# A change to a kernel

A Trainium2 kernel in raw Bass. Each change is traced through the code before it is run; then its result is given, and at the end why.

## The inputs

From the reference program:

~~~python
D_MODEL = 1024
BATCH = 1
SEQ = 1024
DEPTH = 1
CHUNK = 64
RNN_WIDTH = 1024
RNN_HEADS = 8
RNN_HEAD_DIM = RNN_WIDTH // RNN_HEADS
CONV_WIDTH = 4
LRU_C = 8.0
SGU_WIDTH = 1024
SGU_GROUPS = 8
SGU_GROUP_DIM = SGU_WIDTH // SGU_GROUPS
SGU_BLOCK = 2 * CHUNK
D_FF = 3 * D_MODEL
FFN_CONV_WIDTH = 3
N_BRANCHES = 2
N_MOD = 6
EPS = 1e-6
IN_COLS = 2 * RNN_WIDTH + 2 * SGU_WIDTH + N_BRANCHES * D_MODEL
kernel_name = "hybrid_rglru_sgu_convffn_block"
_drawn_inputs = setup_inputs
def setup_inputs(seed: int = 0) -> dict:
    key = jax.random.key(seed)
    ks = jax.random.split(key, 26)
    def nrm(k, shape, scale):
        return jax.random.normal(k, shape, jnp.float32) * scale
    a_c = jax.random.uniform(ks[12], (DEPTH, RNN_WIDTH), jnp.float32, 0.9, 0.999)
    s = a_c ** (1.0 / LRU_C)
    lru_lambda = jnp.log(s) - jnp.log1p(-s)
    return {
        "x": nrm(ks[0], (BATCH, SEQ, D_MODEL), 1.0),
        "c": nrm(ks[1], (BATCH, D_MODEL), 1.0),
        "w_ada": nrm(ks[2], (DEPTH, D_MODEL, N_MOD * D_MODEL), D_MODEL ** -0.5),
        "b_ada": nrm(ks[3], (DEPTH, N_MOD * D_MODEL), 0.02),
        "norm_mix_g": 1.0 + nrm(ks[4], (DEPTH, D_MODEL), 0.05),
        "w_in": nrm(ks[5], (DEPTH, D_MODEL, IN_COLS), D_MODEL ** -0.5),
        "rnn_conv_w": nrm(ks[6], (DEPTH, CONV_WIDTH, RNN_WIDTH), CONV_WIDTH ** -0.5),
        "rnn_conv_b": nrm(ks[7], (DEPTH, RNN_WIDTH), 0.02),
        "lru_w_a": nrm(ks[8], (DEPTH, RNN_HEADS, RNN_HEAD_DIM, RNN_HEAD_DIM), RNN_HEAD_DIM ** -0.5),
        "lru_b_a": nrm(ks[9], (DEPTH, RNN_WIDTH), 0.02),
        "lru_w_x": nrm(ks[10], (DEPTH, RNN_HEADS, RNN_HEAD_DIM, RNN_HEAD_DIM), RNN_HEAD_DIM ** -0.5),
        "lru_b_x": nrm(ks[11], (DEPTH, RNN_WIDTH), 0.02),
        "lru_lambda": lru_lambda,
        "sgu_ln_g": 1.0 + nrm(ks[13], (DEPTH, SGU_WIDTH), 0.05),
        "sgu_ln_b": nrm(ks[14], (DEPTH, SGU_WIDTH), 0.02),
        "sgu_w_s": nrm(ks[15], (DEPTH, SGU_GROUPS, SGU_BLOCK, SGU_BLOCK), SGU_BLOCK ** -0.5),
        "sgu_b_s": 1.0 + nrm(ks[16], (DEPTH, SGU_GROUPS, SGU_BLOCK), 0.1),
        "w_branch_a": nrm(ks[17], (DEPTH, RNN_WIDTH, D_MODEL), RNN_WIDTH ** -0.5),
        "w_branch_b": nrm(ks[18], (DEPTH, SGU_WIDTH, D_MODEL), SGU_WIDTH ** -0.5),
        "w_out": nrm(ks[19], (DEPTH, D_MODEL, D_MODEL), D_MODEL ** -0.5),
        "norm_ffn_g": 1.0 + nrm(ks[20], (DEPTH, D_MODEL), 0.05),
        "w_up": nrm(ks[21], (DEPTH, D_MODEL, 2 * D_FF), D_MODEL ** -0.5),
        "ffn_conv_w": nrm(ks[22], (DEPTH, FFN_CONV_WIDTH, 2 * D_FF), FFN_CONV_WIDTH ** -0.5),
        "ffn_conv_b": nrm(ks[23], (DEPTH, 2 * D_FF), 0.02),
        "w_down": nrm(ks[24], (DEPTH, D_FF, D_MODEL), D_FF ** -0.5),
        "norm_final_g": 1.0 + nrm(ks[25], (D_MODEL,), 0.05),
    }
def setup_inputs(seed=0):
    import zlib
    import numpy as np
    out = dict(_drawn_inputs(seed))
    spreads = {}
    factors = {'lru_b_a': 38.301,
     'lru_b_x': 8.0,
     'sgu_ln_g': 6.996,
     'sgu_ln_b': 28.588,
     'ffn_conv_b': 6.072,
     'rnn_conv_b': 3.577,
     'sgu_b_s': 3.564,
     'norm_ffn_g': 2.725}
    for name, (base, spread) in spreads.items():
        noise = np.random.default_rng([zlib.crc32(name.encode()), seed]).standard_normal(out[name].shape)
        drawn = base * np.exp(spread * noise) if base else spread * noise
        out[name] = __import__('jax').numpy.asarray(drawn.astype(out[name].dtype))
    for name, factor in factors.items():
        out[name] = (out[name] * factor).astype(out[name].dtype)
    return out
~~~

## The kernel

This version passes the check below. Parts that the changes do not touch are left out, as marked.

~~~python
from contextlib import ExitStack
import concourse.bass as bass
from concourse import mybir
F32 = mybir.dt.float32
F32R = mybir.dt.float32r
ALU = mybir.AluOpType
ACT = mybir.ActivationFunctionType
AX = mybir.AxisListType.X
P = 128
HALF = 512
EPS = 1e-6
LRU_C = 8.0
def build(nc, a, out):
    _, S, D = a["x"].shape
    KT = D // P
    NB = S // P
# ... lines 17 to 19 left out
    assert S == 2 * HALF and KT == 8 and G == KT and FT % KT == 0 and a["lru_w_a"].shape[2] == P
# ... lines 21 to 54 left out
    with ExitStack() as ctx:
# ... lines 56 to 59 left out
        TILE = 4 * S
        OFF = {}
        at = BASE
        for name, size in (("H", 8 * 2 * TILE), ("Y", 8 * 2 * TILE), ("X", 8 * TILE),
                           ("WRAW", 2 * TILE), ("WSP", 4 * TILE), ("T", 4 * TILE), ("BD", 3 * KB),
# ... lines 65 to 68 left out
        def place(name, shape, dt, region, offset=0):
            return nc.alloc_sbuf_tensor_at(name, [P] + shape, dt, offset=OFF[region] + offset)
        QUAD = 8 * HALF * 4
        KH = KT // 2
        HALF_OP = KH * P * 4
        def quad(name, region, offset):
            return place(name, [2, KH, HALF], F32R, region, offset)
        yq = place("yq", [4, 2, KH, HALF], F32R, "Y")
        b11, b21, b22, b12 = (yq[:, i, :, :, :] for i in range(4))
        t1q, t2q, t3q = (quad(n, "H", i * QUAD) for i, n in enumerate(("t1q", "t2q", "t3q")))
        t4q = quad("t4q", "Y", 3 * QUAD)
        t1w, t2w, t3w = (place(n, [KH, HALF], F32, "H", i * QUAD + QUAD // 2) for i, n in enumerate(("t1w", "t2w", "t3w")))
        raw = [place(f"raw{i}", [KH, P], F32, r, o) for i, (r, o) in enumerate(
            [("WRAW", i * HALF_OP) for i in range(4)] + [("T", 0), ("T", HALF_OP)])]
        wop = [place(f"wop{i}", [2, KH, P], F32R, "WSP", 2 * i * HALF_OP) for i in range(4)]
        snap_p1 = place("snap_p1", [HALF], F32, "T", 3 * TILE)
        snap_p5 = place("snap_p5", [HALF], F32, "T", 3 * TILE + 4 * HALF)
        snap_u2 = place("snap_u2", [HALF], F32, "BD")
        snap_u2r = place("snap_u2r", [HALF], F32, "T", 2 * TILE)
        xtok = place("xtok", [NB, D], F32, "Y")
        ada_w = [place(f"ada_w{i}", [KT, HALF], F32, r, o * QUAD) for i, (r, o) in enumerate(
            [("H", 0), ("Y", 3), ("H", 1), ("Y", 2)])]
        x0T = place("x0T", [KT, S], F32, "H", 2 * QUAD)
        tn = place("tn", [KT, S], F32, "X")
        sq0 = place("sq0", [S], F32, "T", 1 * TILE)
        prow = place("prow", [4, P], F32, "T", 2 * TILE)
        diag0 = place("diag0", [NB, P], F32, "T", 3 * TILE)
        mod_row = place("mod_row", [HALF], F32, "T", 2 * TILE + 4 * HALF)
        rbc0 = place("rbc0", [S], F32, "T", 1 * TILE)
        part_acc = [place(f"part_acc{i}", [HALF], F32, r, o + i % 2 * 4 * HALF) for i, (r, o) in enumerate(
            [("WSP", 3 * TILE), ("WSP", 3 * TILE), ("T", 3 * TILE), ("T", 3 * TILE)])]
        xc_split = place("xc_split", [2, S], F32R, "X")
        xc = [place(f"xc{i}", [S], F32, "X", (3 - i) * TILE) for i in range(2)]
        gg = [place(f"gg{i}", [S], F32, "X", (4 + i) * TILE) for i in range(2)]
        th, m2 = (place(n, [S], F32, "X", (6 + i) * TILE) for i, n in enumerate(("th", "m2")))
        la_a = place("la_a", [S], F32, "H", 3 * QUAD)
        ti = [place(f"ti{i}", [S], F32, "H", 3 * QUAD + (1 + i) * TILE) for i in range(2)]
        bd_raw = place("bd_raw", [2, P], F32, "BD")
        bd_split = place("bd_split", [2, 2, P], F32R, "BD", 2 * P * 4)
        vv = place("vv", [KT, S], F32, "X")
        tg = [place(f"tg{i}", [S], F32, "T", (1 + i) * TILE) for i in range(2)]
        ws_raw = place("ws_raw", [G, P], F32, "T", 1 * TILE)
        vstage = place("vstage", [G, P], F32, "H", 3 * QUAD)
        sbias = place("sbias", [G, P], F32, "H", 3 * QUAD + TILE)
        vhat = place("vhat", [G, P], F32, "H", 3 * QUAD + 2 * TILE)
        wsT = place("wsT", [G, P], F32, "H", 3 * QUAD + 3 * TILE)
        ya_split = place("ya_split", [KT, 2, S], F32R, "H")
        ya_raw = [place("ya_raw0", [KH, S], F32, "H", 3 * QUAD), place("ya_raw1", [KH, S], F32, "Y")]
        yb_split = [place(f"yb_split{k}", [2, S], F32R, "Y", ((1 + k // 2) % 4) * QUAD + k % 2 * 2 * TILE) for k in range(KT)]
        merged_split = place("merged_split", [KT, 2, S], F32R, "H")
        xT = place("xT", [KT, S], F32, "X")
        mt = place("mt", [S], F32, "T", 3 * TILE)
        ada_ring = [[place("ada_ring0", [D], F32, "X", 6 * TILE), place("ada_ring1", [D], F32, "T", 3 * TILE)],
                    [place(f"ada_ring{2 + i}", [D], F32, "H", 3 * QUAD + i * TILE) for i in range(2)]]
        ada_acc = [place("ada_acc0", [D], F32, "X", 7 * TILE), place("ada_acc1", [D], F32, "H", 3 * QUAD + 2 * TILE)]
        n22, n12 = (place(n, [KH, HALF], F32, "H", (i + 1) * QUAD) for i, n in enumerate(("n22", "n12")))
        HID_AT = [("H", 3 * QUAD), ("H", 3 * QUAD + QUAD // 2), ("T", TILE), ("H", 0)]
        hid = [place(f"hid{i}", [2, S], F32R, r, o) for i, (r, o) in enumerate(HID_AT)]
        hidw = [place(f"hidw{i}", [2, S], F32, r, o) for i, (r, o) in enumerate(HID_AT)]
        part_b = [place(f"part_b{i}", [2, HALF], F32R, r, o) for i, (r, o) in enumerate(HID_AT)]
        part_t = [place(f"part_t{i}", [2, HALF], F32R, r, o) for i, (r, o) in enumerate(HID_AT)]
        raw_t = [place(f"raw_t{i}", [2, HALF], F32, r, o) for i, (r, o) in enumerate(HID_AT)]
        part_3 = [place(f"part_3{i}", [2, HALF], F32R, r, o + TILE) for i, (r, o) in enumerate(HID_AT)]
        DK = 2
        D_SIZE = 2 * DK * HALF * 4
        D_AT = [("Y", 0), ("Y", 1), ("H", 1), ("H", 2), ("H", 3), ("Y", 4), ("Y", 5),
                ("H", 4), ("H", 5), ("Y", 2), ("Y", 3), ("Y", 6), ("Y", 7), ("H", 6)]
        D_FREED = (1, 1, 2, 3, 3, 4, 4, 5, 5, 6, 6, 7, 7)
        dq = [place(f"dq{i}", [2, DK, HALF], F32, r, o * D_SIZE) for i, (r, o) in enumerate(D_AT)]
# ... lines 138 to 144 stand in the diff
        otok = place("otok", [NB, D], F32, "Y", 8 * TILE)
        coff = [0]
        def const(name, shape, dt=F32):
            n = 4
            for d in shape:
                n *= d
            t = place(name, shape, dt, "C", coff[0])
            coff[0] += (n + 31) // 32 * 32
            return t
        pc = const("pc", [4 * P])
        ident = const("ident", [P])
        ones = const("ones", [P])
        mod = const("mod", [6 * KT])
# ... lines 158 to 183 left out
        ps = [ctx.enter_context(nc.psum_tensor(f"ps{i}", [P, 2, HALF], F32)) for i in range(4)]
# ... lines 185 to 197 left out
        tn_ready, norm_hi, norm_lo, spilled = sem("tn_ready"), sem("norm_hi"), sem("norm_lo"), sem("spilled")
# ... lines 199 to 219 left out
        x2_ready, sq2_ready, q2_added = (sem(x) for x in ("x2_ready", "sq2_ready", "q2_added"))
        x2_half, sq2_half, q2_half = sem("x2_half"), sem("sq2_half"), sem("q2_half")
        half_done = sem("half_done")
        ss_ready, ss_root, diag_ready, rbc_ready, nt_ready = (
            sem(x) for x in ("ss_ready", "ss_root", "diag_ready", "rbc_ready", "nt_ready"))
        dsh_ready, t_made = sem("dsh_ready"), sem("t_made")
# ... lines 226 to 228 left out
        part_out = [sem(f"part_{n}_out") for n in ("b", "t", "3")]
        block_landed = [sem(f"block_landed{i}") for i in range(7)]
        tile_done, down_used, fin_ready, sqf_ready, qf_added = (
            sem(x) for x in ("tile_done", "down_used", "fin_ready", "sqf_ready", "qf_added"))
        o_psum, o_act, o_dve, stored = (sem(x) for x in ("o_psum", "o_act", "o_dve", "stored"))
        H = [slice(h * HALF, (h + 1) * HALF) for h in range(2)]
        HB = NB // 2
        SEQ = [("G", 0), ("G", 1)] + [("R", m) for m in range(KT)] + [("ZV", i) for i in range(4)]
        SEQ += [("G", g) for g in range(2, KT)] + [(kind, i) for kind in ("ZU", "A", "B", "O") for i in range(4)]
        NF = len(SEQ)
        SEQ += [("U", u) for u in range(FT)]
        NP = FT // 2 - 2
        CHUNKS = [(c, c + DK) for c in range(0, NP, DK)]
        SEQ += [("M", 0)] + [("D", (KT // 2) * c + i) for c in range(len(CHUNKS)) for i in range(KT // 2)] + [("L", 0)]
        PLAIN = 2
        LATE = (PLAIN + 1, PLAIN + 3)
        ND = KT + KT * len(CHUNKS)
        assert CHUNKS[-1][1] == NP
        AT = {item: pos for pos, item in enumerate(SEQ)}
        BANKS = [(ps[2], ps[1]), (ps[0], ps[3])]
        V_BLOCK = {AT["G", 2 + b] if b < 6 else AT["ZU", b - 6]: b for b in range(NB)}
        ADA_AT = {AT["A", 1]: 0, AT["A", 2]: 1, AT["B", 0]: 2, AT["B", 1]: 3}
        SUMS_AT = {AT["A", 2]: 0, AT["A", 3]: 1, AT["B", 1]: 2, AT["B", 3]: 3}
        def plain(item):
            return item[0] in "ABOML" or item == ("G", 0) or item[0] == "U" and item[1] < PLAIN
        def left_of(item):
            if item[0] in "ML":
                return [f"D{i}" for i in range(4)]
            if item == ("U", 0):
                return ("A11", "A21", "A12", "A22")
            if item == ("G", 0):
# ... lines 260 to 263 left out
        first_op, n_ops, used_at, slot_of, loads, s_slots, block_unit = {}, 0, {}, [], {}, {}, {}
# ... lines 265 to 267 left out
        for item in SEQ:
            first_op[item] = n_ops
# ... lines 270 to 282 left out
            for i, name in enumerate(names):
                slot_of.append(own[name])
                depth.append(CHUNKS[item[1] // (KT // 2)][1] - CHUNKS[item[1] // (KT // 2)][0] if item[0] == "D" else KH)
                if item[0] in "ML":
                    used_at[n_ops] = (tile_done, (KT if item[0] == "L" else 0) + (KT // 2 if i < 2 else KT))
                else:
                    n_used += 1
                    used_at[n_ops] = (used, n_used)
                if len(names) < 7 or name in ("S3", "A12", "A22"):
                    spare.append((own[name][0], n_ops))
                elif name == "S4":
                    spare += [(own["S2"][0], n_ops), (own["S4"][0], n_ops)]
                n_ops += 1
        NO = first_op["O", 0]
        NU = first_op["U", 0]
# ... lines 298 to 313 left out
        def prev_unit(pos, kind, back=1):
# ... lines 315 to 328 left out
        x_keep = nc.dram_tensor("x_keep", (P, KT, S), F32, kind="Internal").ap()
        ya_keep = nc.dram_tensor("ya_keep", (P, KT, S), F32, kind="Internal").ap()
        hid_keep = nc.dram_tensor("hid_keep", (P, 7, 2, FT // 2, HALF), F32, kind="Internal").ap()
        gate_keep = nc.dram_tensor("gate_keep", (P, 2 * KT, S), F32, kind="Internal").ap()
        block = ctx.enter_context(nc.Block())
        @block.sync
        def _(sp):
# ... lines 336 to 343 left out
            def load_modulation(p):
                c0 = (D if p in SCALE_PARTS else 0) + p // 2 * HALF
                for i, k in enumerate((slice(0, KH), slice(KH, KT))):
                    sp.dma_start(ada_w[p][:, k, :], w_ada[:, k, c0:c0 + HALF]).then_inc(ada_landed[p][i], 16)
            def weights(pos, start=0, stop=4):
                kind, u = item = SEQ[pos]
                for name, slot, freed_by in loads[item][start:stop]:
                    if freed_by is not None:
                        sp.wait_ge(f_lo, freed_by + 1)
                    if kind in "ML":
                        i = int(name[1])
                        src = w_down[:, 2 * NP + (2 if kind == "L" else 0) + i % 2, i // 2 * HALF:(i // 2 + 1) * HALF]
# ... lines 356 to 360 left out
                    else:
                        row, half = int(name[1]) - 1, int(name[2]) - 1
                        w, c0 = {"R": (w_in, row * D + u * P), "ZU": (w_in, 2 * D + (2 * u + row) * P),
                                 "ZV": (w_in, 3 * D + (2 * u + row) * P), "G": (w_in, 4 * D + (2 * (u if u > 1 else name[0] == "B") + row) * P),
                                 "A": (w_pa, (2 * u + row) * P), "B": (w_pb, (2 * u + row) * P),
                                 "O": (w_o, (2 * u + row) * P), "U": (w_up, (u + row * FT) * P)}[kind]
# ... lines 367 to 415 left out
            for pos in range(2, NF):
# ... lines 417 to 419 left out
                if g is not None:
# ... lines 421 to 423 left out
                if g is not None:
# ... lines 425 to 436 left out
                if m is not None and m + 1 < KT:
                    load_block_diag(m + 1)
                m = prev_unit(now, "R", 2)
                if m is not None:
# ... lines 441 to 472 left out
            def block_back(c, i):
# ... lines 474 to 477 left out
                elif n < len(dq):
                    sp.wait_ge(*used_at[first_op["U", FT - 1] + D_FREED[n] - 1])
# ... lines 480 to 485 left out
            for pos in range(NF, len(SEQ)):
                kind, u = SEQ[pos - 1]
                j = u // 2 - 1
                spilling = kind == "U" and 2 <= u < 2 * NP + 2
                weights(pos, 0, 2)
                if (kind, u) == ("U", PLAIN + 1):
# ... lines 492 to 494 left out
                if (kind, u) == ("U", FT - 1):
                    block_back(0, 0)
                weights(pos, 2, 3)
                if (kind, u) == ("U", FT - 1):
# ... lines 499 to 505 left out
                elif spilling:
                    part_to_dram(j, "t1")
                    if u > PLAIN:
                        part_to_dram(j, "t3")
                if kind == "U" and u % 2 and u < 2 * NP:
                    part_to_dram(j + 1, "b11")
                if (kind, u) == ("U", FT - 1):
# ... lines 513 to 523 left out
        def _(pool):
# ... lines 525 to 529 left out
            def weight_sums(item, parts=(0, 1)):
# ... lines 531 to 533 left out
                if 0 in parts:
                    if at["S1"][1] is not None:
# ... lines 536 to 541 left out
                    nc.gpsimd.tensor_tensor(a21, a11, a21, ALU.subtract).then_inc(s_made, 1)
                if 1 in parts:
                    pool.wait_ge(f_lo, n0 + 1)
                    pool.wait_ge(s_made, made + 2)
                    nc.gpsimd.tensor_tensor(a11, s1, a11, ALU.subtract).then_inc(s_made, 1)
# ... lines 547 to 549 left out
                    nc.gpsimd.tensor_tensor(s1, a12, a11, ALU.subtract).then_inc(s_made, 1)
            for pos in range(2, AT["A", 0]):
                weight_sums(SEQ[pos])
                m = prev_unit(pos, "R", 2)
                if m is not None:
# ... lines 555 to 560 left out
            for pos in range(NF + PLAIN, len(SEQ) - 1):
# ... lines 562 to 573 left out
        def _(pe):
            PRODUCTS = ((0, 0), (0, 1), (1, 0))
            def token_sums(psum, h, q=q):
                for j in range(HB):
                    last = nc.tensor.matmul(psum[:, j:j + 1], q[:, h * HALF + j * P:h * HALF + (j + 1) * P],
# ... lines 579 to 634 left out
            keep_busy(1, xtok[:, 0, 0:HALF])
# ... lines 636 to 652 left out
            def set_free(pos, tile):
# ... lines 654 to 658 left out
                if m is not None:
                    pe.wait_ge(gates_read, 2 * m + 1 + tile)
                if b is not None:
# ... lines 662 to 666 left out
                if tile == 0 and e is not None:
# ... lines 668 to 680 left out
            def unit(pos, t_base=None, between=None, chunk=None):
# ... lines 682 to 684 left out
                b11_, t1_, t2_, b22_, t3_, b21_, t4_ = UP_BLOCKS if chunk is None else (dq[(7 * chunk + i) % len(dq)][:, :, :, :].bitcast(F32R) for i in range(7))
                def t_ready(i):
                    if t_base is not None:
                        pe.wait_ge(sum_lo, t_base + i)
                def landed(i):
                    if chunk is not None:
                        pe.wait_ge(block_landed[i], 16 * chunk + 16)
                def aside(w):
                    if between is not None:
# ... lines 694 to 722 left out
            def plain_unit(banks, n0, right, free, k_sem=None):
                for s, psum in enumerate(banks):
                    free(s)
                    for k in range(KT):
# ... lines 727 to 729 left out
                        if k_sem is not None and s == 0:
# ... lines 731 to 779 left out
            def between(pos, w):
                past = BANKS[(pos - 1) % 2]
                m = prev_unit(pos, "R")
                if m is not None and w == 4:
# ... lines 784 to 845 left out
            def proj_half(s, h, middle=None, later=None):
                for k in range(KT):
# ... lines 848 to 850 left out
                    if k == KH and middle is not None:
                        middle()
                    if k == KH + 2 and later is not None:
# ... lines 854 to 868 left out
            def second_sums():
                pe.wait_ge(ss_root, 1)
                pe.wait_ge(q2_added, KT)
                token_sums(ps[3][:, 1, :], 1)
            proj_half(0, 1, first_sums, lambda: norm_scale(0))
            proj_half(1, 1)
            def second_unit(pos):
                pe.wait_ge(norm_lo, 3 * KT)
                pe.wait_ge(x2_ready, KT)
                plain_unit(BANKS[pos % 2], first_op[SEQ[pos]], normed, lambda s: None)
            def first_unit():
                left = (b11, b21)
                pe.wait_ge(x2_half, 2)
                for k in range(KT):
# ... lines 883 to 889 stand in the diff
                        if k % KH == 0:
                            ready(n)
                        three(psum[:, 0, :], wop[n % 4], k % KH, left[k // KH], k % KH, k == 0, k == KT - 1)
                pe.wait_ge(x2_ready, KT)
                turns = [(k, s) for k in range(KH) for s in range(2)]
                turns += [(k, s) for s in range(2) for k in range(KH, KT)]
                right = (b12, b22)
                for k, s in turns:
                    if s == 0:
                        pe.wait_ge(norm_lo, 2 * KT + k + 1)
                    done = three(BANKS[0][s][:, 1, :], wop[(NU + 2 * (k // KH) + s) % 4], k % KH, right[k // KH], k % KH,
                                 k == 0, k == KT - 1)
                    if k in (KH - 1, KT - 1):
# ... lines 903 to 940 left out
            for pos in range(NF + 1, len(SEQ) - 1):
# ... lines 942 to 947 left out
                elif u >= PLAIN:
                    unit(pos, t_base=4 if u == PLAIN else None)
# ... lines 950 to 984 left out
        def _(act):
            epsc = eps_t[:, 0:1]
            def hi(n):
                slot, landed, count = slot_of[n]
                act.wait_ge(landed, count)
                if n >= 4:
                    act.wait_ge(*used_at[n - 4])
                nc.scalar.activation(wop[n % 4][:, 0, 0:depth[n], :], raw[slot][:, 0:depth[n], :], ACT.Copy).then_inc(f_hi, 1)
# ... lines 993 to 1038 left out
            def norm_high(k):
                act.wait_ge(tn_ready, k + 1)
                nc.scalar.activation(yq[:, 0:4:3, 0, k, :] if k < KH else yq[:, 1:3, 0, k - KH, :],
                                     tn[:, k, :].rearrange("p (h t) -> p h t", t=HALF), ACT.Identity,
                                     bias=mod[:, k:k + 1]).then_inc(norm_hi, 1)
            u_of = ((t1q, t1w[:, :, :], 1), (t2q, t2w[:, :, :], 2), (t3q, tn[:, 0:KH, H[1]], 4), (t4q, tn[:, KH:KT, H[0]], 3))
# ... lines 1045 to 1061 left out
            hi(0)
            row_copy(1)
            hi(1)
            act.wait_ge(shift_ready, 1)
            norm_high(0)
            hi(2)
            for k in range(1, KH):
                norm_high(k)
            for n in range(3, 7):
                hi(n)
# ... lines 1072 to 1074 left out
            hi(7)
# ... lines 1076 to 1201 left out
            hi(8)
            hi(9)
            gate_tanh(0, 1)
            u_high(3)
            hi(10)
            gate_tanh(1, 0)
            for pos in range(2, AT["A", 0]):
                kind, u = SEQ[pos]
                n0 = first_op[kind, u]
                m, m_past = prev_unit(pos, "R"), prev_unit(pos, "R", 2)
                b = V_BLOCK[pos] if pos in V_BLOCK else None
                for w in range(7):
                    if w in (1, 2, 3):
                        snap(pos, w - 1)
                    if m is not None and w == 2:
                        hi(n0 + 4)
                        conv_high(m)
                    if w == 0:
                        if m is not None:
                            block_diag_high(m)
                        elif pos > 2:
                            OUT[SEQ[pos - 1][0]](pos - 1, 1)
                        if SEQ[pos] == ("G", 2):
                            stage(0)
                    if w == 1 and m is not None:
                        gate_gelu(pos - 1)
                    if w == 2:
                        if pos == 2:
                            u_high(2)
                        if b is not None:
                            deviation(b)
# ... lines 1233 to 1235 left out
                    if w == 3:
                        if pos == 2:
                            gate_tanh(1, 1)
                        if b is not None and b + 1 < NB:
                            stage(b + 1)
                        if SEQ[pos] == ("ZU", 3):
                            ya_high(2)
                            ya_high(3)
                        if SEQ[pos] == ("ZV", 1):
                            act.wait_ge(ws_psum, 1)
                            nc.scalar.activation(wsT[:, :, :], blocks(BANKS[(pos - 1) % 2][0]), ACT.Copy).then_inc(ws_ready, 1)
                    if w == 5:
                        if SEQ[pos] == ("ZU", 3):
                            ya_high(4)
                            ya_high(5)
                    if w == 6 and kind == "R":
                        conv_start(pos)
                    if m is None or w < 5 and w != 1:
                        hi(n0 + w + 3)
                    if m_past is not None and w == 2:
                        decay_root(m_past)
                    if m is not None and w == 4:
                        gate_pair(m, BANKS[(pos - 1) % 2])
                        decay(m, hi, n0 + 8)
                    if m is not None and w == 6:
                        hi(n0 + 9)
                    if w == 6 and kind != "R":
                        OUT[kind](pos, 0)
            def merged_high(k):
                act.wait_ge(mb_done, k + 1)
                if k >= 6:
                    act.wait_ge(mod_ready, 4)
                nc.scalar.activation(merged_split[:, k, 0, :], xT[:, k, :], ACT.Copy).then_inc(mg_hi, 1)
            for pos in range(AT["A", 0], NF - 4):
                kind, i = SEQ[pos]
                n0 = first_op[kind, i]
                for w in range(4):
# ... lines 1273 to 1284 left out
                    hi(n0 + w + 3)
            merged_high(7)
            hi(NO + 3)
            def proj(m):
                act.wait_ge(x2_ready, m + 1)
                if m:
                    act.wait_ge(q2_added, m)
                nc.scalar.activation(sq[:, :], xT[:, m, :], ACT.Square).then_inc(sq2_ready, 1)
                hi(NO + 2 * m + 4)
                hi(NO + 2 * m + 5)
# ... lines 1295 to 1307 left out
            square(KT - 2, 0, q2_added, KT - 2, sq2_half)
# ... lines 1309 to 1311 left out
            def norm_high(n):
                h, k = divmod(n, KT)
                act.wait_ge(nt_ready, n + 1)
                scaled, piece = ((n11, n21), (n12, n22))[h][k // KH][:, k % KH, :], ((b11, b21), (b12, b22))[h][k // KH]
# ... lines 1316 to 1320 left out
            square(KT - 2, 1, q2_added, KT - 2, sq2_ready)
            hi(NU)
            hi(NU + 1)
            norm_high(2)
            act.wait_ge(x2_ready, KT)
            square(KT - 1, 1, q2_added, KT - 1, sq2_ready)
            norm_high(3)
            hi(NU + 2)
            hi(NU + 3)
# ... lines 1330 to 1333 left out
            def tap(u, s, pos):
                n0, slot = first_op["U", u], hid_slot(u)
                if u < PLAIN:
# ... lines 1337 to 1382 left out
            def t_high(i):
                dst, src = ((t1q, t1w), (t2q, t2w), (t3q, t3w), (t4q, n21))[i]
                act.wait_ge(t_made, KH * (i + 1))
                if i == 1:
                    act.wait_ge(t_made, 3 * KH)
                if i == 3:
                    act.wait_ge(*used_at[first_op["U", 1] + 3])
                nc.scalar.activation(dst[:, 0, :, :], src[:, :, :], ACT.Copy).then_inc(sum_hi, 1)
            hi(NU + 4)
            t_high(0)
            hi(NU + 5)
            tap(0, 0, NF)
            hi(NU + 6)
            tap(0, 1, NF)
            t_high(1)
            hi(NU + 7)
            gelu(0)
            t_high(2)
            hi(NU + 8)
            hi(NU + 9)
            part_high(0, "b11")
            hi(NU + 10)
            tap(1, 0, NF + 1)
            for pos in range(NF + PLAIN, len(SEQ) - 1):
# ... lines 1407 to 1409 left out
                if kind == "M":
                    tap(FT - 1, 1, pos - 1)
                    gelu(FT - 1)
                    hi(n0 + 3)
                    hid_high(FT - 1)
                    for n in range(n0 + 4, n0 + 7):
                        hi(n)
                    continue
                for w in range(7):
                    if w in (1, 2, 3):
                        snap(pos, w - 1)
                    if kind == "U":
                        if w == 0:
                            tap(u - 1, 1, pos - 1)
                        if w == 1 and u == PLAIN:
                            t_high(3)
                        if w == 1:
                            gelu(u - 1)
                        if u >= 2 * NP + 1:
                            if w == 5:
                                hid_high(u - 1)
                            if u == 2 * NP + 1 and w in (0, 3, 6):
                                part_high(j, {0: "b21", 3: "t4", 6: "b22"}[w])
                        elif u == PLAIN:
                            if w == 2:
                                part_high(j, "t1")
                        elif u % 2:
                            if u == PLAIN + 1 and w == 1:
                                part_high(j, "t3")
                            b21_at = 2 if u == PLAIN + 1 else 0
                            t4_at = 5 if u in LATE else 3
                            if w == b21_at:
                                part_high(j, "b21")
                            if w == t4_at:
                                part_high(j, "t4")
                            if w == 5:
                                part_high(j, "b22")
                            if w == 6:
                                part_high(j + 1, "b11")
                        elif w in (2, 5, 6):
                            part_high(j, {2: "t1", 5: "t2", 6: "t3"}[w])
                    if n0 + w + 3 < n_ops:
                        hi(n0 + w + 3)
                    if w == 6 and kind == "U":
                        tap(u, 0, pos)
                        if u == PLAIN:
                            part_high(j, "t2")
            hi(n_ops - 1)
# ... lines 1458 to 1487 left out
        def _(dve):
# ... lines 1489 to 1496 left out
            def lo(n):
                dve.wait_ge(f_hi, n + 1)
                kd = depth[n]
                V.tensor_tensor(wop[n % 4][:, 1, 0:kd, :], raw[slot_of[n][0]][:, 0:kd, :], wop[n % 4][:, 0, 0:kd, :].bitcast(F32),
                                ALU.subtract).then_inc(f_lo, 1)
# ... lines 1502 to 1581 left out
            def norm_low(k):
                dve.wait_ge(norm_hi, k + 1)
                low = yq[:, 0:4:3, :, k, :] if k < KH else yq[:, 1:3, :, k - KH, :]
                V.scalar_tensor_tensor(low[:, :, 1, :], tn[:, k, :].rearrange("p (h t) -> p h t", t=HALF), mod[:, k:k + 1],
                                       low[:, :, 0, :].bitcast(F32), ALU.add, ALU.subtract).then_inc(norm_lo, 1)
            def u_sum(dst, x, y):
                V.tensor_tensor(dst, x, y, ALU.subtract).then_inc(u_made, 1)
            u_of = ((t1q, t1w[:, :, :]), (t2q, t2w[:, :, :]), (t3q, tn[:, 0:KH, H[1]]), (t4q, tn[:, KH:KT, H[0]]))
            def u_low(i):
# ... lines 1591 to 1595 left out
                if i in (0, 3):
                    V.tensor_tensor(dst[:, 1, :, :], src, dst[:, 0, :, :].bitcast(F32), ALU.subtract).then_inc(sum_lo, 1)
                else:
                    for k in range(KH):
                        bias = mod[:, KH + k:KH + k + 1] if i == 1 else dsh1[:, k:k + 1]
                        dve.wait_ge(sum_hi, (KH + 1) * (i - 1) + k + 2)
                        last = V.scalar_tensor_tensor(dst[:, 1, k, :], src[:, k, :], bias, dst[:, 0, k, :].bitcast(F32),
                                                      ALU.add, ALU.subtract)
# ... lines 1604 to 1609 left out
            lo(0)
            normed(1)
            mod_columns(1).then_inc(shift_ready, 1)
            lo(1)
            norm_low(0)
            lo(2)
# ... lines 1616 to 1620 left out
            lo(3)
            mod_pieces(2, range(KT))
            mod_pieces(3, range(2))
            lo(4)
# ... lines 1625 to 1627 left out
            lo(5)
            mod_columns(3).then_inc(shift_ready, 1)
            dve.wait_ge(shift_ready, 2)
            V.tensor_tensor(dsh1[:, :], mod[:, KH:KT], mod[:, 0:KH], ALU.subtract).then_inc(dsh_ready, 1)
            lo(6)
# ... lines 1633 to 1635 left out
            lo(7)
# ... lines 1637 to 1641 left out
            u_sum(t1w[:, :, :], tn[:, 0:KH, H[1]], tn[:, 0:KH, H[0]])
            dve.wait_ge(u_made, 1)
            u_sum(t2w[:, :, :], tn[:, KH:KT, H[1]], t1w[:, :, :])
# ... lines 1645 to 1648 left out
            lo(8)
            lo(9)
            u_low(1)
            u_sum(tn[:, 0:KH, H[1]], tn[:, KH:KT, H[1]], tn[:, 0:KH, H[1]])
            lo(10)
            def conv(m, banks):
                x, src = xc[m % 2], flat(banks[0])
                dve.wait_ge(tap0, m + 1)
                for d in range(1, CW):
                    tap = V.scalar_tensor_tensor(x[:, d:S], src[:, 0:S - d], C("rnn_conv_w", (CW - 1 - d) * KT + m), x[:, d:S],
# ... lines 1659 to 1662 left out
            def block_diag_low(m):
                dve.wait_ge(bd_hi, m + 1)
                V.tensor_tensor(bd_split[:, 1, :, :], bd_raw[:, :, :], bd_split[:, 0, :, :].bitcast(F32),
                                ALU.subtract).then_inc(bd_lo, 1)
            def conv_low(m):
                dve.wait_ge(xc_hi, m + 1)
                V.tensor_tensor(xc_split[:, 1, :], xc[m % 2][:, :], xc_split[:, 0, :].bitcast(F32), ALU.subtract)\
# ... lines 1670 to 1689 left out
            def v_norm(b, bank):
                dve.wait_ge(sd_ready, b + 1)
                step(V.reciprocal(rsd[:, :], sd[:, :]))
                V.tensor_scalar(vhat[:, :, :], blocks(bank), mv[:, 0:1], rsd[:, 0:1], ALU.subtract, ALU.mult)\
# ... lines 1694 to 1710 left out
            def ya_low(k):
                dve.wait_ge(ya_hi, k + 1)
                V.tensor_tensor(ya_split[:, k, 1, :], ya_raw[k // KH][:, k % KH, :], ya_split[:, k, 0, :].bitcast(F32),
                                ALU.subtract).then_inc(ya_lo, 1)
            def yb_low(k):
                dve.wait_ge(yb_hi, k + 1)
                V.tensor_tensor(yb_split[k][:, 1, :], vv[:, k, :], yb_split[k][:, 0, :].bitcast(F32), ALU.subtract)\
                 .then_inc(yb_lo, 1)
            for pos in range(2, AT["A", 0]):
# ... lines 1720 to 1724 left out
                for w in range(7):
                    if w >= 4:
                        join(pos, w - 4)
                    if m is not None and w == 5:
                        gated_input(m)
                    if m is not None:
# ... lines 1731 to 1735 left out
                    if m_past is not None and w == 1:
                        decay_square(m_past)
                    if m_past is not None and w == 3:
                        scan_input(m_past)
                        scan(m_past)
                    if b is not None:
# ... lines 1742 to 1762 left out
                    lo(n0 + w + 3)
# ... lines 1764 to 1798 left out
            def merged_low(k):
                dve.wait_ge(mg_hi, k + 1)
                V.tensor_tensor(merged_split[:, k, 1, :], xT[:, k, :], merged_split[:, k, 0, :].bitcast(F32),
                                ALU.subtract).then_inc(mg_lo, 1)
            for pos in range(AT["A", 0], NF - 4):
# ... lines 1804 to 1806 left out
                for w in range(4):
# ... lines 1808 to 1815 left out
                    lo(n0 + w + 3)
# ... lines 1817 to 1821 left out
                    if pos in ADA_AT:
                        e = ADA_AT[pos]
                        late = 2 if e == 3 else 4
                        for k in range(late * (w - 2), late * (w - 1)) if e % 2 and w >= 2 else range(2 * w, 2 * w + 2) if e % 2 == 0 else ():
# ... lines 1826 to 1838 left out
            lo(NO + 3)
# ... lines 1840 to 1845 left out
            def rms_diag(h):
                dve.wait_ge(ss_root, 1 + h)
                step(inverse_root(h))
                V.tensor_tensor(diag[:, HB * h:HB * h + HB, :], ident[:, :].unsqueeze(1).to_broadcast([P, HB, P]),
                                rs[:, HB * h:HB * h + HB].unsqueeze(2).to_broadcast([P, HB, P]), ALU.mult)\
                 .then_inc(diag_ready, 1)
# ... lines 1852 to 1855 left out
            def add_square(m):
                dve.wait_ge(sq2_ready, m + 1)
                if m == 0:
                    V.tensor_copy(q[:, :], sq[:, :]).then_inc(q2_added, 1)
                else:
                    dve.wait_ge(q2_added, m)
                    V.tensor_tensor(q[:, :], q[:, :], sq[:, :], ALU.add).then_inc(q2_added, 1)
            def proj(m):
# ... lines 1864 to 1868 left out
                lo(NO + 2 * m + 4)
                lo(NO + 2 * m + 5)
# ... lines 1871 to 1881 left out
            add_square_half(0, sq2_half, 1, q2_added, KT - 2, q2_half)
# ... lines 1883 to 1885 left out
            rms_diag(0)
            V.tensor_tensor(dsh[:, :], mod[:, 3 * KT + KH:4 * KT], mod[:, 3 * KT:3 * KT + KH], ALU.subtract).then_inc(dsh_ready, 1)
            def scaled_of(n):
                h, k = divmod(n, KT)
                return ((n11, n21), (n12, n22))[h][k // KH][:, k % KH, :]
            def h2_scaled(n):
                h, k = divmod(n, KT)
                if k == 0:
                    dve.wait_ge(rbc_ready, h + 1)
                V.scalar_tensor_tensor(scaled_of(n), xT[:, k, H[h]], s2[:, k:k + 1], ps[3][:, h, :],
                                       ALU.mult, ALU.mult).then_inc(nt_ready, 1)
            def h2_lo(n):
# ... lines 1898 to 1900 left out
                V.scalar_tensor_tensor(piece[:, 1, k % KH, :], scaled_of(n),
                                       mod[:, 3 * KT + k:3 * KT + k + 1], piece[:, 0, k % KH, :].bitcast(F32),
                                       ALU.add, ALU.subtract).then_inc(norm_lo, 1)
            h2_scaled(0)
            h2_scaled(1)
            proj_half(0, 1)
            h2_lo(0)
            add_square_half(1, sq2_ready, KT - 1, q2_added, KT - 2, q2_added)
            lo(NU)
            lo(NU + 1)
            h2_lo(1)
            h2_scaled(2)
            proj_half(1, 1)
            h2_scaled(3)
            h2_lo(2)
            add_square_half(1, sq2_ready, KT, q2_added, KT - 1, q2_added)
            h2_lo(3)
            h2_scaled(4)
            lo(NU + 2)
# ... lines 1920 to 1942 stand in the diff
                dst, src = hidw[hid_slot(u)][:, 1 - s, :], flat(BANKS[pos % 2][s])
                f, k = u + s * FT, FW - 1 - d
                if d == 1:
                    dve.wait_ge(tap0ab, 2 * u + s + 1)
                else:
                    dve.wait_ge(vch, conv_at[u, s])
                tap = V.scalar_tensor_tensor(dst[:, d:S], src[:, 0:S - d],
                                             C("ffn_conv_w01" if k < 2 else "ffn_conv_w2", k % 2 * 2 * FT + f), dst[:, d:S],
                                             ALU.mult, ALU.add)
                if d == 1:
                    conv_at[u, s] = step_number(tap)
                else:
                    tap.then_inc(taps_done, 1)
# ... lines 1956 to 1960 left out
            def hid_low(u):
                slot = hid_slot(u)
                dve.wait_ge(hid_hi, u - 2 * NP + 1)
                V.tensor_tensor(hid[slot][:, 1, :], hidw[slot][:, 1, :], hid[slot][:, 0, :].bitcast(F32),
                                ALU.subtract).then_inc(hid_lo, 1)
            def part_sum(j, part):
# ... lines 1967 to 1982 left out
                V.tensor_tensor(dst, x, y, ALU.subtract).then_inc(part_raw, 1)
            def part_low(j, part):
# ... lines 1985 to 1993 left out
                V.tensor_tensor(dst[:, 1, :], src, dst[:, 0, :].bitcast(F32), ALU.subtract).then_inc(part_lo, 1)
# ... lines 1995 to 1998 left out
                    dve.wait_ge(*used_at[first_op[SEQ[pos]] + 6])
                dve.wait_ge(joined, 3 * block_unit[SEQ[pos]] + (2 if s else 3))
                V.scalar_tensor_tensor(xT[:, m, :], flat(BANKS[pos % 2][s]), mod[:, 5 * KT + m:5 * KT + m + 1],
                                       xT[:, m, :], ALU.mult, ALU.add).then_inc(down_used, 1)
            def middle_evict(m, pos):
                dve.wait_ge(tile_done, m + 1)
                V.scalar_tensor_tensor(xT[:, m, :], flat(BANKS[pos % 2][m % 2]), mod[:, 5 * KT + m:5 * KT + m + 1],
                                       xT[:, m, :], ALU.mult, ALU.add).then_inc(down_used, 1)
            def t_low(i):
                dst, src = ((t1q, t1w), (t2q, t2w), (t3q, t3w), (t4q, n21))[i]
                dve.wait_ge(sum_hi, 3 + 2 * KH + i)
                if i == 1:
# ... lines 2011 to 2017 stand in the diff
            lo(NU + 5)
            dve.wait_ge(dsh_ready, 2)
            for k in range(KH):
                V.scalar_tensor_tensor(t3w[:, k, :], n22[:, k, :], dsh[:, k:k + 1], n12[:, k, :],
                                       ALU.add, ALU.subtract).then_inc(t_made, 1)
            conv_tap(0, 0, 1, 0)
            conv_tap(0, 0, 2, 0)
            lo(NU + 6)
            t_low(0)
            conv_tap(0, 1, 1, 0)
            conv_tap(0, 1, 2, 0)
            lo(NU + 7)
            dve.wait_ge(t_made, 2 * KH)
            for k in range(KH):
                V.scalar_tensor_tensor(n21[:, k, :], n21[:, k, :], mod[:, 3 * KT + KH + k:3 * KT + KH + k + 1],
                                       t2w[:, k, :], ALU.add, ALU.subtract).then_inc(t_made, 1)
            t_low(1)
            lo(NU + 8)
            gate_mul(0)
            lo(NU + 9)
            t_low(2)
            part_low(0, "b11")
            lo(NU + 10)
            for pos in range(NF + PLAIN, len(SEQ) - 1):
# ... lines 2042 to 2044 left out
                if kind == "M":
                    conv_tap(FT - 1, 0, 1, pos - 1)
                    conv_tap(FT - 1, 0, 2, pos - 1)
                    lo(n0 + 3)
# ... lines 2049 to 2055 left out
                    lo(n0 + 4)
                    hid_low(FT - 1)
                    middle_evict(4, pos)
                    lo(n0 + 5)
                    for m in range(5, KT):
                        middle_evict(m, pos)
                    lo(n0 + 6)
                    continue
                for w in range(7):
                    if w >= 4:
                        join(pos, w - 4)
                    if w == 0:
                        if kind == "D" and u:
                            evict(pos - 1, 1)
                        if (kind, u) == ("U", PLAIN):
                            lo(n0 + 3)
                    if kind == "U":
# ... lines 2073 to 2075 left out
                        if w == 2 and u == PLAIN:
                            t_low(3)
                        if w in (1, 2):
                            conv_tap(u - 1, 1, w, pos - 1)
                        if w == 3:
                            gate_mul(u - 1)
                        if u >= 2 * NP + 1 and w == 6:
                            hid_low(u - 1)
                        if u % 2 and u <= 2 * NP + 1:
                            if u == PLAIN + 1 and w == 0:
                                part_sum(j, "t3")
                            if u == PLAIN + 1 and w == 1:
                                part_low(j, "t3")
                            if w == (2 if u == PLAIN + 1 else 0):
                                part_low(j, "b21")
                            if w == 2:
                                part_sum(j, "t4")
                                part_low(j, "t2")
                            if w == (5 if u in LATE else 4):
                                part_low(j, "t4")
                            if w == 5 and u < 2 * NP or w == 6 and u > 2 * NP:
                                part_low(j, "b22")
                            if w == 6 and u < 2 * NP:
                                part_low(j + 1, "b11")
                        elif u % 2 == 0 and u <= 2 * NP:
                            if w == 1:
                                part_sum(j, "t1")
                            if w == (5 if u == PLAIN else 4):
                                part_sum(j, "t2")
                                part_low(j, "t1")
                            if w == 5 and u > PLAIN:
                                part_sum(j, "t3")
                            if w == 6 and u > PLAIN:
                                part_low(j, "t3")
                    late = kind == "U" and u in LATE
                    if late and w == 5:
                        lo(n0 + 7)
                    if n0 + w + 3 < n_ops and (w or (kind, u) != ("U", PLAIN)) and not (late and w == 4):
                        lo(n0 + w + 3)
                    if w == 6 and kind == "D":
                        evict(pos, 0)
            evict(len(SEQ) - 2, 1)
            lo(n_ops - 1)
            LB, OB = BANKS[(len(SEQ) - 1) % 2], BANKS[len(SEQ) % 2]
            quarter = [LB[0][:, 0, :], LB[0][:, 1, :], LB[1][:, 0, :], LB[1][:, 1, :]]
            def last_evict(i):
                h, m = divmod(i, KT)
                dve.wait_ge(tile_done, KT + i + 1)
                V.scalar_tensor_tensor(xT[:, m, H[h]], quarter[i % 4], mod[:, 5 * KT + m:5 * KT + m + 1],
                                       xT[:, m, H[h]], ALU.mult, ALU.add).then_inc(down_used, 1)
            def out_half(i):
                dve.wait_ge(o_psum, i + 1)
                V.tensor_scalar(otok[:, i, H[1]], OB[i % 2][:, 1, :], rs[:, i:i + 1], None, ALU.mult).then_inc(o_dve, 1)
            for i in range(KT + 5):
# ... lines 2130 to 2159 left out
~~~

## The check

Each version is built for the chip and then run in the instruction-level simulator with its race detector on. The run must end, and the outputs must be finite and agree with the reference within bounds. A version can fail by a data race, a semaphore race, a deadlock, NaN or inf, wrong values, a read of memory that it has not written, or a refusal by the build. The simulator fills memory that was never written with NaN and refuses most reads of bytes that still belong to an earlier tile.

## Change 1, to the kernel above

~~~diff
--- before.py
+++ after.py
@@ -138,7 +138,8 @@
         q = place("q", [S], F32, "T", 3 * TILE)
         sq = place("sq", [S], F32, "Y", 3 * QUAD)
         diag = place("diag", [NB, P], F32, "Y", 3 * QUAD + TILE)
-        n11, n21 = place("n11", [KH, HALF], F32, "Y", 3 * QUAD + 2 * TILE), place("n21", [KH, HALF], F32, "T", TILE)
+        n11_rows, n21 = place("n11_rows", [KH, S], F32, "H", 3 * QUAD), place("n21", [KH, HALF], F32, "T", TILE)
+        n11 = n11_rows[:, :, 0:HALF]
         qf = place("qf", [S], F32, "H", QUAD)
         sqf = [place(f"sqf{i}", [HALF], F32, "H", QUAD + TILE + i * 4 * HALF) for i in range(4)]
         fin = place("fin", [KT, S], F32, "Y")
@@ -883,7 +884,7 @@
                     pe.wait_ge(norm_lo, KT + k + 1)
                     if k == KH - 1:
                         second_sums()
-                    if k == KH + 2:
+                    if k == KH + 1:
                         norm_scale(1)
                     for s, psum in enumerate(BANKS[0]):
                         n = NU + 2 * (k // KH) + s
@@ -1920,23 +1921,26 @@
             lo(NU + 3)
             h2_lo(4)
             h2_scaled(5)
+            dve.wait_ge(q2_added, KT)
+            rms_diag(1)
             h2_lo(5)
             h2_scaled(6)
-            dve.wait_ge(q2_added, KT)
-            rms_diag(1)
+            h2_scaled(7)
             h2_lo(6)
-            h2_scaled(7)
+            h2_scaled(KT)
             h2_lo(7)
-            for k in range(2):
-                h2_scaled(KT + k)
+            h2_scaled(KT + 1)
             for k in range(KT):
-                if k < KH:
-                    dve.wait_ge(nt_ready, KT + k + 1)
-                    V.tensor_tensor(t1w[:, k, :], n12[:, k, :], n11[:, k, :], ALU.subtract).then_inc(t_made, 1)
-                    dve.wait_ge(t_made, k + 1)
                 h2_lo(KT + k)
                 if k + 2 < KT:
                     h2_scaled(KT + k + 2)
+            def left_difference(k):
+                dve.wait_ge(nt_ready, KT + k + 1)
+                V.tensor_tensor(t1w[:, k, :], n12[:, k, :], n11[:, k, :], ALU.subtract).then_inc(t_made, 1)
+            left_difference(0)
+            lo(NU + 4)
+            for k in range(1, KH):
+                left_difference(k)
             dve.wait_ge(x2_ready, KT)
             conv_at = {}
             def conv_tap(u, s, d, pos):
@@ -2011,7 +2015,6 @@
                     dve.wait_ge(t_made, 4 * KH)
                 V.tensor_tensor(dst[:, 1, :, :], src[:, :, :], dst[:, 0, :, :].bitcast(F32), ALU.subtract).then_inc(sum_lo, 1)
             dve.wait_ge(norm_lo, 3 * KT)
-            lo(NU + 4)
             for k in range(KH):
                 V.scalar_tensor_tensor(t2w[:, k, :], n22[:, k, :], mod[:, 3 * KT + KH + k:3 * KT + KH + k + 1],
                                        t1w[:, k, :], ALU.add, ALU.subtract).then_inc(t_made, 1)
~~~

### Trace

1. The diff, hunk by hunk.
 - Placement: `n11` leaves `"Y", 3 * QUAD + 2 * TILE` and becomes the first HALF columns of `n11_rows` [KH, S] at `"H", 3 * QUAD`. `n21` stays.
 - PE, `first_unit`: `norm_scale(1)` moves from k == KH + 2 to k == KH + 1.
 - DVE, order: `dve.wait_ge(q2_added, KT)` and `rms_diag(1)` move ahead of `h2_lo(5)`, and the `h2_scaled` calls shift.
 - DVE, loop over k: the `t1w` subtraction and `dve.wait_ge(t_made, k + 1)` leave the loop. `left_difference` takes over the subtraction after the loop, without the `t_made` wait.
 - DVE, `lo(NU + 4)`: it moves from after `dve.wait_ge(norm_lo, 3 * KT)` to between `left_difference(0)` and `left_difference(1)`.

2. Space and earlier tenants of the new `n11`. TILE = 4096 and QUAD = 16384 = 4 TILE, and region H holds 16 TILE. `n11_rows` is 4 x 4096 bytes, so it fills TILEs 12 to 15 exactly and ends at the region's end. `merged_split` [KT, 2, S] also lies at H, and its k = 6 and 7 are these four TILEs. Row r of `n11` is then the token-half-0 columns of `merged_split[:, 6 + r // 2, r % 2, :]`. Can the first write, `h2_scaled(0)`, hit data still being projected? It waits `rbc_ready` 1. The PE raises that by `norm_scale(0)`, called inside `proj_half(0, 1, ...)`, and its sums need the projected half 0 of every m. The Trainium skill's TensorE page says matmuls start and complete in program order, so the half-0 reads are over. Half-1 reads by `proj_half(0, 1)` and `proj_half(1, 1)` concern columns 512 to 1023, which `n11` does not touch. The matmul lines themselves are left out.

3. Later tenants of the new `n11`. `hidw` slots 0 and 1 lie at H 3*QUAD and H 3*QUAD + QUAD // 2. ACT's first `tap(0, 0, NF)` could overwrite `n11` before it is read. ACT runs `hi(NU + 4)`, `t_high(0)`, `hi(NU + 5)`, `tap(0, 0, NF)`. `t_high(0)` starts with `act.wait_ge(t_made, KH * (i + 1))`, that is t_made >= 4, reached only after all four `left_difference` calls have read `n11`. The other readers, ACT's `norm_high` and DVE's `h2_lo`, precede by `norm_hi` and the queue. That suspicion closes on the `t_high(0)` wait.

4. The old `n11` place. `b12` is `yq[:, 3]`, Y TILEs 12 to 15, with its low part in TILEs 14 and 15, where old `n11` lay. The old loop had to subtract row k before `h2_lo(KT + k)` wrote low row k over `n11` row k; the `t_made` wait ordered that. With `n11` in H, the overwrite is gone. The wait had a second effect, though, taken up in step 7.

5. PE and DVE order for half 1. PE at k = 3 needs norm_lo >= 12, so `h2_lo(3)`, then runs `second_sums()`. DVE has issued `h2_lo(3)`, `lo(NU + 2)`, `lo(NU + 3)`, `h2_lo(4)` and `h2_scaled(5)` before `rms_diag(1)`, which waits ss_root 2. PE needs f_lo only for NU to NU + 1 up to k = 3, already made. PE at k = 5 needs norm_lo >= 14, so `h2_lo(5)`, now behind `rms_diag(1)`; `norm_scale(1)` follows there. No cycle arises between these two. ACT's second root stands in lines left out (1330 to 1333). nt_ready is 6 at that point, so `norm_high` up to n = 5 can pass; whether the root comes before `norm_high(6)` is not visible, and no finding rests on it. `h2_scaled(8)` now precedes `h2_lo(7)`, and rbc_ready 2 needs only norm_lo 14, which `h2_lo(5)` gives.

6. `lo(NU + 4)`. It waits f_hi NU + 5. ACT's `hi(NU + 4)` waits `used_at[NU]`, which PE gives in the right-hand pass at k = KH - 1, after norm_lo 2*KT + 4, hence `h2_lo(11)`. All `h2_lo` calls are issued earlier on DVE, and `hi(NU + 4)` comes before ACT's t_made wait. No cycle.

7. The removed wait. The old sequence for k = 0..3 wrote `t1w[:, k, :]` with `.then_inc(t_made, 1)` and at once ran `dve.wait_ge(t_made, k + 1)`. After k = 3, DVE had itself seen t_made >= 4, so all four `t1w` rows had landed. The next reader on DVE is
 `V.scalar_tensor_tensor(t2w[:, k, :], n22[:, k, :], ..., t1w[:, k, :], ALU.add, ALU.subtract)`.
 Does another wait order `t1w` now? The new DVE stream is:
 - `left_difference(0)`: waits nt_ready 9, writes row 0, t_made becomes 1 on completion.
 - `lo(NU + 4)`: waits f_hi NU + 5.
 - `left_difference(1)` to `(3)`: wait nt_ready 10, 11, 12; write rows 1 to 3, t_made up to 4.
 - `dve.wait_ge(x2_ready, KT)`.
 - `dve.wait_ge(norm_lo, 3 * KT)`.
 - `t2w` for k = 0: reads `t1w` row 0; then k = 1, 2, 3 read rows 1, 2, 3.

8. Each of those waits, tested. nt_ready was brought to 16 by `h2_scaled(15)`, issued before `left_difference(0)`. norm_lo 24 is the increment of `h2_lo(15)`, also before it. x2_ready counts the projected residual and does not follow from `t1w`. f_hi NU + 5 comes from ACT's `hi(NU + 4)`, which precedes ACT's first t_made wait, so it carries no knowledge of row 0. Between the definitions only Python closures are built (`conv_at`, `conv_tap`, `hid_low` and so on), which issue nothing. No increment met by a DVE wait comes after any `t1w` write.

9. Does the queue order suffice? The Trainium skill's VectorE page says that the DRAIN does not make a same-engine read-after-write safe, and that the compiler too wants a semaphore for one. It also measured one intervening DVE op as removing the stale read, so the distance of three operations or more here may hide the fault on silicon. The race detector judges ordering, however. The kernel waits on such pairs even at distance: `dve.wait_ge(t_made, 2 * KH)` stands before the `n21` loop although `t3w`, conv taps and `lo` lie between it and `t2w`. The next t_made wait on DVE is that one, after the `t2w` reads.

10. Operands. `n11[:, k, :]` is a unit-step 512-element fp32 row in SBUF, legal for DVE and ACT. `t1w` (H TILEs 2 and 3) overlaps neither `n12` (4, 5), `n22` (8, 9) nor `n11` (12 to 15).

11. Weighing. The move of `n11` is closed by `rbc_ready` and by `t_high(0)`; the earlier `rms_diag(1)` shows no cycle in the printed lines, with a remainder on ACT's unseen root. The unordered pair, `left_difference` writing `t1w` and the `t2w` loop reading it, stands on every schedule. The forecast is a report of a data race on `t1w`.

Verdict before the run: it fails with a data race (chance of passing: 6 in 100).

### Result

The version failed with a data race.

~~~text
RaceCondition: Single-core race (core 0)
READ(t1w_54) without proper synchronization with prior op WRITE(t1w_54) which is DVE instruction #672, but this READ is only synchronized with DVE instructions through #671.
Prior Instruction I-15252 : DVE TensorTensor wait:S[nt_ready]>=9 out=[dt.float32@t1w_54_set:[[2048, 128], [1, 512]]] in=[dt.float32@n12_128_set:[[2048, 128], [1, 512]], dt.float32@n11_rows_170_set:[[4096, 128], [1, 512]]] op=AluOpType.subtract  update:S[t_made]++1
Current Instruction I-15263 : DVE TensorScalarPtr wait:S[norm_lo]>=24 out=[dt.float32@t2w_55_set:[[2048, 128], [1, 512]]] in=[dt.float32@n22_127_set:[[2048, 128], [1, 512]], dt.float32@mod_182_set+28:[[48, 128], [1, 1]], dt.float32@t1w_54_set:[[2048, 128], [1, 512]]] op0=AluOpType.add reverse0=False op1=AluOpType.subtract reverse1=False apply_transpose=False is_tensor_scalar_addr=False is_scalar_tensor_tensor=True is_tensor_tensor_scan=False negate_second_output=False  update:S[t_made]++1
~~~

## Trying a fix

Step 7 found this fault. DVE #672 is `left_difference(0)`, writing row 0 of `t1w`; I-15263, the first `t2w` operation, reads that row synchronized only through #671, because `norm_lo` >= 24 ends there. A repair must make DVE wait `t_made` >= KH before the `t2w` loop.

~~~diff
--- before.py
+++ after.py
@@ -2016,4 +2016,5 @@
                 V.tensor_tensor(dst[:, 1, :, :], src[:, :, :], dst[:, 0, :, :].bitcast(F32), ALU.subtract).then_inc(sum_lo, 1)
             dve.wait_ge(norm_lo, 3 * KT)
+            dve.wait_ge(t_made, KH)
             for k in range(KH):
                 V.scalar_tensor_tensor(t2w[:, k, :], n22[:, k, :], mod[:, 3 * KT + KH + k:3 * KT + KH + k + 1],
~~~

The four `left_difference` calls raise `t_made` to 4, so the new wait covers all `t1w` rows. It cannot deadlock, since they precede it on DVE, and the `t2w` increments come after it. The later thresholds 8, 12 and 16 keep their meaning. The space is unchanged. The remaining risk is a later fault that this race hid, such as one where `hidw` takes over the place of `n11`; the `t_made` wait in `t_high(0)` should cover that. Chance of passing: 93 in 100.

The patched version passed the check.

The run confirms that the wait removes the reported race on `t1w` and that no second fault was hidden in the checked program; the patched version was not run on a chip. The patch cures the fault and keeps the `n11` move, the earlier `rms_diag(1)` and the later subtractions. It gives up only DVE's freedom to start `t2w` before row 3 lands. The same wait right after the `left_difference` loop would also serve. The "must" of the try is too strict: a DVE wait on `sum_hi` for the increment of ACT's `t_high(0)`, which itself waits for `t_made` >= KH, would order the `t1w` rows as well.

## Why change 1 failed

The deciding rule is the Trainium skill's VectorE page: the DRAIN does not make a same-engine read-after-write safe. Before the change, `dve.wait_ge(t_made, k + 1)` inside the loop ordered the overwrite of `n11`; the `t2w` reads were covered by `dve.wait_ge(norm_lo, 3 * KT)` as well, because the subtractions stood before `h2_lo(15)`, and the change moved them behind it.

On a chip, four DVE operations stand between write and read of row 0, and three for rows 1 to 3. The same page measured one intervening DVE operation as removing the stale read, so likely only the checker objects here; not run.

The trace in hindsight. The forecast was right, and steps 7 and 8 decided it. Step 10 is false where it says "`n12` (4, 5), `n22` (8, 9)". `enumerate(("n22", "n12"))` at `(i + 1) * QUAD` puts `n22` in TILEs 4 and 5 and `n12` in 8 and 9; no overlap follows either way. Step 5 left ACT's second root open in omitted lines; the failing run already reached `t2w`, past `rms_diag(1)`, so no deadlock arose there. Step 2 leaned on omitted matmul lines and step 6 on omitted increments. The patched version passed with the `n11` move and the earlier `rms_diag(1)` in place, though neither was run alone.

To carry over. When a same-engine wait is removed because the overwrite it guarded has gone, look for later reads of the same result on that engine which also relied on it, and check that a remaining wait is met by an increment at or after the write.
